# Rescheduling of the top-k attention half: logits issued together, new PSUM banks and SBUF slots for its probabilities and outputs, and the waits that go with them

A Trainium2 kernel in raw Bass, reviewed for correctness before it was run.

## The reference

~~~python
import math
import jax, jax.numpy as jnp
from jax import lax
import numpy as np
D_MODEL = 1024
BATCH = 1
SEQ = 256
DEPTH = 2
CHUNK = 64
Q_BLOCK = 128
SPARSE_Q_BLOCK = 64
D_MIX = D_MODEL
D_A = D_MIX // 2
D_B = D_MIX - D_A
HEAD_DIM = 64
A_HEADS = D_A // HEAD_DIM
B_HEADS = D_B // (2 * HEAD_DIM)
B_VDIM = 2 * HEAD_DIM
IDX_HEADS = 4
IDX_DIM = 64
TOPK_MAX = 256
ROPE_THETA = 500000.0
ROT_DIM = HEAD_DIM // 4
EPS = 1e-6
D_PLE = 256
NEG_INF = -1e30
D_IN = 3 * D_A + IDX_HEADS * IDX_DIM + IDX_DIM + IDX_HEADS + D_A + 4 * D_B
kernel_name = "hybrid_dsa_diffattn_sandwich_ple"
def _rmsnorm(x, g):
    x32 = x.astype(jnp.float32)
    y = x32 * lax.rsqrt(jnp.mean(x32 * x32, axis=-1, keepdims=True) + EPS)
    return (y * g.astype(jnp.float32)).astype(x.dtype)
def _rope_tables(seq, dtype):
    pos = jnp.arange(seq, dtype=jnp.float32)
    inv = ROPE_THETA ** (-jnp.arange(0, ROT_DIM, 2, dtype=jnp.float32) / ROT_DIM)
    ang = pos[:, None] * inv[None, :]
    return jnp.cos(ang).astype(dtype), jnp.sin(ang).astype(dtype)
def _partial_rope(x, cos, sin):
    half = ROT_DIM // 2
    x1 = x[..., :half]
    x2 = x[..., half:ROT_DIM]
    c = cos[None, :, None, :]
    s = sin[None, :, None, :]
    return jnp.concatenate([x1 * c - x2 * s, x2 * c + x1 * s, x[..., ROT_DIM:]], axis=-1)
def _to_blocks(a, blk):
    b, s = a.shape[:2]
    return a.reshape((b, s // blk, blk) + a.shape[2:]).swapaxes(0, 1)
def _from_blocks(a):
    nb, b, blk = a.shape[:3]
    return a.swapaxes(0, 1).reshape((b, nb * blk) + a.shape[3:])
def _split_in(z):
    sizes = (D_A, D_A, D_A, IDX_HEADS * IDX_DIM, IDX_DIM, IDX_HEADS, D_A,
             B_HEADS * 2 * HEAD_DIM, B_HEADS * 2 * HEAD_DIM, B_HEADS * B_VDIM, D_B)
    offs = [int(o) for o in np.cumsum(sizes)[:-1]]
    return jnp.split(z, offs, axis=-1)
def _dsa_attention(q, k, v, qi, ki, wi, top_k):
    seq = q.shape[1]
    spos = jnp.arange(seq, dtype=jnp.int32)
    ki32 = ki.astype(jnp.float32)
    def block(args):
        qb, qib, wib, tpos = args
        limit = (tpos // CHUNK + 1) * CHUNK
        dots = jnp.einsum('bqhd,bsd->bqhs', qib.astype(jnp.float32), ki32) * (IDX_DIM ** -0.5)
        iscore = jnp.einsum('bqhs,bqh->bqs', jax.nn.relu(dots), wib.astype(jnp.float32))
        adm = spos[None, :] < limit[:, None]
        iscore = jnp.where(adm[None], iscore, -jnp.inf)
        _, idx = lax.top_k(iscore, top_k)
        valid = idx < limit[None, :, None]
        kg = jax.vmap(lambda kk, ii: kk[ii])(k, idx)
        vg = jax.vmap(lambda vv, ii: vv[ii])(v, idx)
        logits = jnp.einsum('bqhd,bqkhd->bhqk', qb, kg).astype(jnp.float32) * (HEAD_DIM ** -0.5)
        logits = jnp.where(valid[:, None], logits, NEG_INF)
        probs = jax.nn.softmax(logits, axis=-1).astype(v.dtype)
        return jnp.einsum('bhqk,bqkhd->bqhd', probs, vg)
    out = lax.map(block, (_to_blocks(q, SPARSE_Q_BLOCK), _to_blocks(qi, SPARSE_Q_BLOCK),
                          _to_blocks(wi, SPARSE_Q_BLOCK), spos.reshape(-1, SPARSE_Q_BLOCK)))
    out = _from_blocks(out)
    return out.reshape(out.shape[0], seq, -1)
def _diff_attention(q, k, v, lam, lam_init, sub_g):
    seq = q.shape[1]
    spos = jnp.arange(seq, dtype=jnp.int32)
    schunk = spos // CHUNK
    def block(args):
        qb, tpos = args
        allowed = schunk[None, :] <= (tpos // CHUNK)[:, None]
        logits = jnp.einsum('bqhcd,bshcd->bchqs', qb, k).astype(jnp.float32) * (HEAD_DIM ** -0.5)
        logits = jnp.where(allowed, logits, NEG_INF)
        probs = jax.nn.softmax(logits, axis=-1)
        attn = (probs[:, 0] - lam * probs[:, 1]).astype(v.dtype)
        return jnp.einsum('bhqs,bshe->bqhe', attn, v)
    out = _from_blocks(lax.map(block, (_to_blocks(q, Q_BLOCK), spos.reshape(-1, Q_BLOCK))))
    out = _rmsnorm(out, sub_g) * (1.0 - lam_init)
    return out.reshape(out.shape[0], seq, -1)
def setup_inputs(seed: int = 0) -> dict:
    key = jax.random.key(seed)
    ks = jax.random.split(key, 14)
    f32 = jnp.float32
    def nrm(k, shape, scale):
        return jax.random.normal(k, shape, f32) * scale
    return {
        "x": nrm(ks[0], (BATCH, SEQ, D_MODEL), 1.0),
        "p": nrm(ks[1], (DEPTH, BATCH, SEQ, D_PLE), 1.0),
        "pre_norm_g": 1.0 + nrm(ks[2], (DEPTH, D_MODEL), 0.02),
        "w_in": nrm(ks[3], (DEPTH, D_MODEL, D_IN), D_MODEL ** -0.5),
        "w_out": nrm(ks[4], (DEPTH, D_MIX, D_MODEL), D_MIX ** -0.5),
        "post_norm_g": 1.0 + nrm(ks[5], (DEPTH, D_MODEL), 0.02),
        "lambda_q1": nrm(ks[6], (DEPTH, HEAD_DIM), 0.1),
        "lambda_k1": nrm(ks[7], (DEPTH, HEAD_DIM), 0.1),
        "lambda_q2": nrm(ks[8], (DEPTH, HEAD_DIM), 0.1),
        "lambda_k2": nrm(ks[9], (DEPTH, HEAD_DIM), 0.1),
        "subln_g": 1.0 + nrm(ks[10], (DEPTH, B_VDIM), 0.02),
        "w_ple_gate": nrm(ks[11], (DEPTH, D_MODEL, D_MODEL), D_MODEL ** -0.5),
        "w_ple_proj": nrm(ks[12], (DEPTH, D_PLE, D_MODEL), D_PLE ** -0.5),
        "ple_norm_g": 1.0 + nrm(ks[13], (DEPTH, D_MODEL), 0.02),
    }
def reference(x, p, pre_norm_g, w_in, w_out, post_norm_g, lambda_q1, lambda_k1, lambda_q2,
              lambda_k2, subln_g, w_ple_gate, w_ple_proj, ple_norm_g):
    bsz, seq, _ = x.shape
    top_k = min(TOPK_MAX, seq // 4)
    cos, sin = _rope_tables(seq, x.dtype)
    for i in range(DEPTH):
        h = _rmsnorm(x, pre_norm_g[i])
        z = h @ w_in[i]
        qa, ka, va, qi, ki, wi, ga, qb, kb, vb, gb = _split_in(z)
        qa = _partial_rope(qa.reshape(bsz, seq, A_HEADS, HEAD_DIM), cos, sin)
        ka = _partial_rope(ka.reshape(bsz, seq, A_HEADS, HEAD_DIM), cos, sin)
        va = va.reshape(bsz, seq, A_HEADS, HEAD_DIM)
        qi = _partial_rope(qi.reshape(bsz, seq, IDX_HEADS, IDX_DIM), cos, sin)
        ki = _partial_rope(ki[:, :, None, :], cos, sin)[:, :, 0, :]
        wi = wi * (IDX_HEADS ** -0.5)
        oa = _dsa_attention(qa, ka, va, qi, ki, wi, top_k)
        qb = _partial_rope(qb.reshape(bsz, seq, B_HEADS * 2, HEAD_DIM), cos, sin).reshape(bsz, seq, B_HEADS, 2, HEAD_DIM)
        kb = _partial_rope(kb.reshape(bsz, seq, B_HEADS * 2, HEAD_DIM), cos, sin).reshape(bsz, seq, B_HEADS, 2, HEAD_DIM)
        vb = vb.reshape(bsz, seq, B_HEADS, B_VDIM)
        lam_init = 0.8 - 0.6 * math.exp(-0.3 * i)
        lam = (jnp.exp(jnp.sum(lambda_q1[i].astype(jnp.float32) * lambda_k1[i].astype(jnp.float32)))
               - jnp.exp(jnp.sum(lambda_q2[i].astype(jnp.float32) * lambda_k2[i].astype(jnp.float32)))
               + lam_init)
        ob = _diff_attention(qb, kb, vb, lam, lam_init, subln_g[i])
        y = jnp.concatenate([oa * jax.nn.silu(ga), ob * jax.nn.silu(gb)], axis=-1) @ w_out[i]
        x = x + _rmsnorm(y, post_norm_g[i])
        gate = jax.nn.sigmoid(x @ w_ple_gate[i])
        e = (p[i] @ w_ple_proj[i]) * gate
        x = x + _rmsnorm(e, ple_norm_g[i])
    return x
_drawn_inputs = setup_inputs
def setup_inputs(seed=0):
    import zlib
    import numpy as np
    out = dict(_drawn_inputs(seed))
    spreads = {}
    factors = {}
    for name, (base, spread) in spreads.items():
        noise = np.random.default_rng([zlib.crc32(name.encode()), seed]).standard_normal(out[name].shape)
        drawn = base * np.exp(spread * noise) if base else spread * noise
        out[name] = __import__('jax').numpy.asarray(drawn.astype(out[name].dtype))
    for name, factor in factors.items():
        out[name] = (out[name] * factor).astype(out[name].dtype)
    return out
~~~

## The kernel before

This version passed the check below.

Parts that the change does not touch are left out, as marked.

~~~python
import math
from contextlib import ExitStack
import concourse.bass as bass
from concourse import mybir
DEPTH, SEQ, D_MODEL, D_PLE = 2, 256, 1024, 256
P = 128
NB = SEQ // P
KT = D_MODEL // P
HEAD = 64
CHUNK = 64
TOPK = min(256, SEQ // 4)
D_HALF = D_MODEL // 2
A_HEADS, B_HEADS, IDX_HEADS = 8, 4, 4
ROT = HEAD // 4
EPS = 1e-6
NEG = -1e30
INADMISSIBLE = -1e38
TAKEN = -3e38
IDX_W = IDX_HEADS * HEAD + HEAD + IDX_HEADS
N = 512
_sizes = [D_HALF, D_HALF, D_HALF, IDX_HEADS * HEAD, HEAD, IDX_HEADS, D_HALF, D_HALF, D_HALF, D_HALF, D_HALF]
_off = [sum(_sizes[:i]) for i in range(len(_sizes))]
COL = dict(QA=_off[0], KA=_off[1], VA=_off[2], IDX=_off[3], GA=_off[6], QB=_off[7], KB=_off[8], VB=_off[9],
           GB=_off[10])
KU = 2
IN_CHUNKS = ["IDX", "QB", "KB", "VB", "QA", "KA", "VA", "GB", "GA"]
UNITS = [("PLE", n, 0, KU, N) for n in range(2)]
for _c in IN_CHUNKS:
    UNITS += [(_c, 0, k, KU, IDX_W if _c == "IDX" else N) for k in range(0, KT, KU)]
WO_K = [4, 6, 0, 2]
for _c in ("WO", "WG"):
    UNITS += [(_c, n, k, KU, N) for n in range(2) for k in (WO_K if _c == "WO" else range(0, KT, KU))]
U = len(UNITS)
FIRST = {}
for _i, _u in enumerate(UNITS):
    FIRST.setdefault(_u[0], _i)
FIRST_OF = {}
for _i, _u in enumerate(UNITS):
    FIRST_OF.setdefault((_u[0], _u[1]), _i)
LAST_OF = {(_u[0], _u[1]): _i for _i, _u in enumerate(UNITS)}
UQ = KT // KU
B0_ORDER = [("PLE", 0), ("PLE", 1)] + [(c, 0) for c in IN_CHUNKS] + [("WO", 0), ("WO", 1), ("WG", 0), ("WG", 1)]
RAW_SLOTS, SLOTS = 5, 10
LENT = range(RAW_SLOTS, RAW_SLOTS + 6)
START = 10
HOLD = 2
LEAD, PACE = 8, 1.75
WARM = 5
UE = KU * N
PLACE = dict(
    lam=15,
    QB=[5, 3],
    KB=[9, 12],
    QA=[25, 29],
    KA=[32, 37],
    S=[12, 15, 18, 34, 42, 43],
    E=[13, 16, 24, 36, 42, 43],
    R=[16, 16, 19, 19, 24, 24, 40, 43, 44, 44, 44, 45],
    PT=[19, 23, 26, 40, 41, 45, 46, 50, 51],
    PV=[20, 25, 28, 42, 52, 52],
    glu=46,
    hv=[21, 27],
    hn=[23, 29],
    topk=[[0, 0, 2, 6, 6, 7, 10, 11], [12, 24, 24, 25, 26, 26, 27, 31]],
    y=[51, 52, 53])
S_WITH = {1: 2, 4: 5}
def layer_steps(L):
    out = []
    def mms(chunk, order, side):
        for i, (u, b) in enumerate(order):
            out.append(("mm", FIRST[chunk] + u, b))
            out.extend(side.get(i, ()))
    both = [(u, b) for u in range(UQ) for b in range(NB)]
    one = lambda b, n=UQ: [(u, b) for u in range(n)]
    ple = [(n, b) for n in range(2) for b in range(NB)]
    t8 = lambda src, b: [("t8", src, b, 0), ("t8", src, b, 1)]
    y8 = lambda b, half: [("t8", "y", b, half)]
    if L == 0:
        i0 = FIRST["IDX"]
        out += [("g8",), ("pT", 0), ("wh", 0), ("gb", 0), ("plo",), ("hp", 0), ("wl", 0), ("hr", 0, 0), ("hr", 0, 1),
                ("wh", 1), ("mm", 0, 0), ("mm", 0, 1), ("gb", 1), ("hg", 0, 0), ("hp", 1), ("hg", 0, 1), ("hr", 1, 0),
                ("emb", 0, 0), ("wl", 1), ("tp", 0, 0), ("emb", 0, 1), ("hr", 1, 1), ("ta", 0, 0), ("tp", 0, 1),
# ... lines 83 to 98 left out
        mms("IDX", one(1), {})
        mms("QB", one(1), {2: [("TI", 1)], 3: [("D",)]})
    mid = [[] for _ in range(7 * len(both))]
    placed = [(PLACE["lam"], ("lam",)), (PLACE["glu"], ("glu", 0))]
    for kind in ("S", "E", "R", "PT", "PV"):
        placed += [(i, (kind, n)) for n, i in enumerate(PLACE[kind])]
    for kind in ("hv", "hn"):
        placed += [(i, (kind, b)) for b, i in enumerate(PLACE[kind])]
    for chunk in ("QB", "KB", "QA", "KA"):
        placed += [(i, ("T", chunk, b)) for b, i in enumerate(PLACE[chunk])]
    for b in range(NB):
        placed += [(i, ("topk", b, r)) for r, i in enumerate(PLACE["topk"][b])]
    placed += [(PLACE["y"][0], ("t8", "y", 0, 1)), (PLACE["y"][1], ("t8", "y", 0, 0)), (PLACE["y"][2], ("ylo", 0))]
    rank = {"glu": 0, "PV": 1, "PT": 2, "T": 3, "S": 4, "E": 5, "hv": 6, "hn": 7, "R": 8, "topk": 9,
            "lam": 10, "t8": 11, "ylo": 12}
    for i, step in sorted(placed, key=lambda q: (q[0], 5.5 if q[1] == ("PV", 3) else rank[q[1][0]], q[1][1:])):
        mid[i].append(step)
    for c, chunk in enumerate(["KB", "VB", "QA", "KA", "VA", "GB"]):
        mms(chunk, one(0) + one(1), dict(enumerate(mid[c * len(both):(c + 1) * len(both)])))
    mms("GA", one(0) + one(1), dict(enumerate(mid[6 * len(both):])))
    mixed = [(u, 0) for u in (0, 1, 2, 3, 4)] + [(u, 1) for u in (0, 1)] + [(u, 0) for u in (5, 6, 7)] \
        + [(u, 1) for u in (2, 3, 4, 5, 6, 7)]
    mms("WO", mixed, {0: y8(1, 1), 3: y8(1, 0), 4: [("ylo", 1), ("post0", 0, 0)], 10: [("post0", 0, 1)], 11: [("post1", 0), ("post0", 1, 0)],
                      14: t8("x", 0) + ([("pT", L + 1)] if L + 1 < DEPTH else [])})
    mms("WG", mixed, {0: [("post0", 1, 1)], 1: [("post1", 1)], 3: t8("x", 1), 4: [("ple0", 0, 0, L), ("psq", 0, 0, L)],
                      10: [("ple0", 0, 1, L), ("psq", 0, 1, L)], 11: [("ple1", 0, L), ("ple0", 1, 0, L)],
                      12: ([("pre", 0, L + 1)] if L + 1 < DEPTH else []) + [("psq", 1, 0, L)]})
    if L + 1 == DEPTH:
        out += [("last", 0), ("last", 1), ("last", 2)]
    return out
def all_steps():
    steps = [(L, s) for L in range(DEPTH) for s in layer_steps(L)]
    pieces = [pos for pos, (L, s) in enumerate(steps) if s[0] == "mm"]
    first_use, last_use = {}, {}
    held = set()
    for i, pos in enumerate(pieces):
        L, (_, u, b) = steps[pos]
        first_use.setdefault(L * U + u, i)
# ... lines 137 to 140 left out
    for g in reversed(range(DEPTH * U)):
        latest[g] = min(first_use[g] - LEAD, latest.get(g + 1, 10 ** 6) - PACE)
    high, low = [[] for _ in steps], [[] for _ in steps]
    at = 0
# ... lines 145 to 157 left out
def build(nc, x, p, pre_norm_g, w_in, w_out, post_norm_g, lambda_q1, lambda_k1, lambda_q2, lambda_k2, subln_g,
          w_ple_gate, w_ple_proj, ple_norm_g, rope, out):
    fp32, f32r, bf16 = mybir.dt.float32, mybir.dt.float32r, mybir.dt.bfloat16
    ALU, ACT, AX = mybir.AluOpType, mybir.ActivationFunctionType, mybir.AxisListType
    STEPS, HIGH, LOW = all_steps()
    ctx = ExitStack()
    with ctx:
        def sb(name, shape, dt=fp32):
            return ctx.enter_context(nc.sbuf_tensor(name, shape, dt))
        def sem(name):
            return ctx.enter_context(nc.semaphore(name))
# ... lines 169 to 223 left out
        proj = [ctx.enter_context(nc.psum_tensor(f"proj{i}", [P, N], fp32)) for i in range(4)]
        sc = [ctx.enter_context(nc.psum_tensor(f"sc{i}", [P, N], fp32)) for i in range(2)]
        tr = ctx.enter_context(nc.psum_tensor("tr", [P, N], fp32))
        pv = ctx.enter_context(nc.psum_tensor("pv", [P, N], fp32))
# ... lines 228 to 288 left out
        Z_ORDER = ["QB", "KB", "QA", "KA"]
        def z_view(chunk, b):
            half = Z_ORDER.index(chunk) % 2
            return work[:, b, half * N:(half + 1) * N]
        tr_steps = [s for s in layer_steps(0) if s[0] in ("TI", "T", "PT")]
        TRN = len(tr_steps)
        QK_WHOLE = [("QB", 0), ("QA", 0)]
        QK_SPLIT = [s[1:] for s in tr_steps if s[0] == "T" and s[1:] not in QK_WHOLE]
        def tr_index(L, s):
            return L * TRN + tr_steps.index(s) + 1
        def s_task(i):
            g, r = divmod(i, 6)
            if r < 2:
                return g, 0, list(range(r, 8, 2)), P
            q, odd = divmod(r - 2, 2)
            return g, 1, [4 * q + odd, 4 * q + odd + 2], SEQ
        def pt_task(n):
            if n < 3:
                si = [0, 2, 4][n]
                _, b, maps, keys = s_task(si)
                return 0, b, [(m // 2, kt, si, j * keys + kt * P)
                              for j, m in enumerate(maps) for kt in range(b + 1)]
            if n < 5:
                return 1, 0, [(h, 0, 6 + h % 2, h // 2 * P) for h in range(4 * (n - 3), 4 * (n - 2))]
            q, j = divmod(n - 5, 2)
            return 1, 1, [(4 * q + 2 * j + odd, kt, 8 + 2 * q + odd, j * SEQ + kt * P)
                          for kt in range(2) for odd in range(2)]
        PT_OF_S = {}
        for n_ in range(9):
            for _, _, s_, _ in pt_task(n_)[2]:
                PT_OF_S[s_] = n_
        PV_TASKS = [[0], [1], [2], [3, 4], [5, 6], [7, 8]]
        PV_OF_PT = {n: m for m, members in enumerate(PV_TASKS) for n in members}
        PV_GROUP = [(0, 0, [0]), (0, 1, [1, 2]), (1, 0, [3]), (1, 1, [4, 5])]
        def s_bank(i):
            return proj[2 + i % 2] if i // 2 in S_WITH.values() else sc[i % 2]
        def pt_slot(n):
            return kT[:, :, :] if n == 8 else pT[:, n % 3, :, :]
        T8_BASE = dict(h=0, y=4, x=8)
        def t8_index(kind, b, half):
            return T8_BASE[kind] + 2 * b + (1 - half if kind == "y" else half)
        NQ = N // 2
        tail_ssq = ssq[:, 1, 1, :]
        tail_bank = [proj[3], tr]
        def tail_cols(q, tile):
            return tile[:, 1, N + q * NQ:N + (q + 1) * NQ]
        def dots_of(b, odd):
            return [tr, pv][odd][:, 0:2 * P] if b == 0 else sc[odd][:, :]
        block = ctx.enter_context(nc.Block())
        @block.sync
        def _(sp):
            def load_x(b):
                sp.dma_start(resid[:, b, :], x[0, b * P:(b + 1) * P, :]).then_inc(x_in[b], 16)
            sp.dma_start(p_raw[:, :, :], p[0, 0].rearrange("(q j) d -> q j d", j=2)).then_inc(p_in[0], 16)
            for g in range(DEPTH * U):
                L, u = divmod(g, U)
                chunk, n, k0, nk, cols = UNITS[u]
                if chunk == "PLE":
                    src = w_ple_proj[L, :, n * N:(n + 1) * N]
                elif chunk == "WO":
                    src = w_out[L, k0 * P:(k0 + nk) * P, n * N:(n + 1) * N]
                elif chunk == "WG":
# ... lines 351 to 369 left out
        def _(pool):
# ... lines 371 to 387 left out
            link(nc.gpsimd.memset(causal[:, :], 0.0))
            nc.gpsimd.memset(causal[0:CHUNK, SEQ - CHUNK:SEQ], NEG).then_inc(const_done, 1)
            rot_user = [None]
            def rope_rows(view, heads, b, done, value):
# ... lines 392 to 460 left out
        def _(act):
            def copy(dst, src, scale=1.0):
                return nc.scalar.activation(dst, src, ACT.Copy, scale=scale)
            def square_resid(L, b):
# ... lines 465 to 467 left out
            def emb_copy(L, n, b):
                wait_sum(act, L, "PLE", n, b)
                if L > 0:
                    act.wait_ge(e_done, (L - 1) * 4 + 2 * b + n + 1)
                copy(emb[:, b, n * N:(n + 1) * N], proj[bank_of("PLE", n, b, L)][:, :]).then_inc(ple_out, 1)
            def gate_sigmoid(L, chunk, b):
                if chunk == "GA":
# ... lines 475 to 483 left out
            for pos, (L, s) in enumerate(STEPS):
                for g in HIGH[pos]:
                    nk, cols = UNITS[g % U][3:]
                    act.wait_ge(*landed(g))
                    if g == 0:
                        copy(w_hi[:, 0, N:UE], landing(0, UE)[:, N:UE]).then_inc(hi_done, 1)
                        continue
                    if g == 1:
                        copy(w_hi[:, 1, 0:N], landing(1, N)).then_inc(half_hi[1], 1)
                        copy(w_hi[:, 1, N:UE], landing(1, UE)[:, N:UE]).then_inc(hi_done, 1)
                        continue
                    if g >= SLOTS:
                        act.wait_ge(unit_used, g - SLOTS + 1)
                    copy(w_hi[:, g % SLOTS, 0:nk * cols], landing(g, nk * cols)).then_inc(hi_done, 1)
                kind = s[0]
                if kind == "mm":
# ... lines 500 to 513 left out
                    if chunk == "IDX":
                        nqk = 5 * HEAD
                        copy(z_idx[:, b, 0:nqk], ps[:, 0:nqk], r)
                        copy(z_idx[:, b, nqk:nqk + HEAD], ps[:, 4 * HEAD:nqk], r)
                        copy(w_idx[:, b, :], ps[:, nqk:nqk + IDX_HEADS], r).then_inc(idx_out, 1)
                    elif chunk in Z_ORDER:
                        copy(z_view(chunk, b), ps[:, :], r).then_inc(z_out, 1)
                    elif chunk in ("VB", "VA"):
                        if chunk == "VA" and b == 0:
                            act.wait_ge(rope_z, L * 8 + 8)
                        copy(v_all[:, b, int(chunk == "VA"), :], ps[:, :], r).then_inc(v_out, 1)
                    else:
                        gate_sigmoid(L, chunk, b)
# ... lines 527 to 551 left out
                elif kind == "t8":
                    i = t8_index(s[1], s[2], s[3])
                    if s[1] == "y" and s[3] == 0:
                        act.wait_ge(ya_done, L * 2 + s[2] + 1)
                        copy(act_hi[:, s[2], 0:4, :], y_mix[1][s[2]]).then_inc(at_hi, 1)
                        continue
                    act.wait_ge(t8_done, L * 12 + i + 1)
                    copy(act_hi[:, s[2], 4 * s[3]:4 * s[3] + 4, :].rearrange("p k t -> p (k t)"),
                         sc[i % 2][:, :]).then_inc(at_hi, 1)
                elif kind == "TI":
                    b = s[1]
                    act.wait_ge(tr_done, tr_index(L, s))
                    copy(idxT[:, :, b * P:(b + 1) * P], tr[:, 0:3 * P].rearrange("p (j t) -> p j t", j=3))\
                        .then_inc(tr_out, 1)
                elif kind == "T":
                    chunk, b = s[1:]
                    act.wait_ge(tr_done, tr_index(L, s))
                    g, src = int(chunk[1] == "A"), tr[:, :].rearrange("p (j t) -> p j t", j=4)
                    if chunk[0] == "Q" and b == 0:
                        copy(qT[g][:, :, 0:P], src, HEAD ** -0.5).then_inc(tr_out, 1)
                    elif chunk[0] == "Q":
                        copy(q_hi[:, :, :], src, HEAD ** -0.5).then_inc(qk_hi_done, 1)
                    else:
                        if b == 0:
                            copy(kT[:, :, :], src)
                        copy(k_hi[:, :, b * P:(b + 1) * P], src).then_inc(qk_hi_done, 1)
                elif kind == "D":
                    for i in range(4):
                        b, odd = divmod(i, 2)
                        act.wait_ge(dots_done, L * 4 + i + 1)
                        nc.scalar.activation(probs[:, i, 0:2 * P * (b + 1)], dots_of(b, odd), ACT.Relu,
                                             scale=HEAD ** -0.5 * IDX_HEADS ** -0.5).then_inc(relu_done, 1)
                elif kind == "E":
                    for i in (2 * s[1], 2 * s[1] + 1):
                        g, b, maps, keys = s_task(i)
                        act.wait_ge(max_done, L * 12 + i + 1)
                        for j, m in enumerate(maps):
                            last = nc.scalar.activation(probs[:, i % 4, j * keys:(j + 1) * keys],
                                                        probs[:, i % 4, j * keys:(j + 1) * keys], ACT.Exp,
                                                        bias=neg_max[:, i % 2, j:j + 1], scale=-1.0,
                                                        accum_out=row_sum[:, g, b, m:m + 1])
                        last.then_inc(exp_done, 1)
                elif kind == "PT":
                    n = s[1]
                    act.wait_ge(tr_done, tr_index(L, s))
                    if 3 <= n < 8:
                        act.wait_ge(pv_done, L * 6 + PV_OF_PT[n - 3] + 1)
                    copy(pt_slot(n).rearrange("p t q -> p (t q)"), tr[:, :]).then_inc(tr_out, 1)
                elif kind == "PV":
                    for g, b, members in PV_GROUP:
                        if g == 0 and s[1] == members[-1]:
                            act.wait_ge(pv_done, L * 6 + members[-1] + 1)
                            act.wait_ge(mix_done, L * 3 + (1 if b == 0 else 3))
                            for h in range(B_HEADS):
                                last = nc.scalar.activation(y_mix[0][b][:, h, :], pv[:, h * P:(h + 1) * P],
                                                            ACT.Square, scale=row_rec[:, 0, b, 2 * h:2 * h + 1],
                                                            accum_out=ssq_h[:, b, h:h + 1])
                            last.then_inc(sqh_done, 1)
                        elif g == 1 and s[1] == members[-1]:
                            act.wait_ge(pv_done, L * 6 + members[-1] + 1)
                            copy(y_mix[1][b], pv[:, :].rearrange("p (j t) -> p j t", j=4)).then_inc(pv_out, 1)
                elif kind == "post0":
                    b, n = s[1:]
                    wait_sum(act, L, "WO", n, b)
                    if b == 1:
                        act.wait_ge(sq_done[1], L * 4 + n + 1)
                    nc.scalar.activation(gate[:, n, :], proj[bank_of("WO", n, b)][:, :], ACT.Square,
                                         scale=D_MODEL ** -0.5, accum_out=ssq[:, 1, b, n:n + 1]).then_inc(sq_done[1], 1)
                elif kind == "ple0":
                    b, n, M = s[1:]
                    wait_sum(act, M, "WG", n, b)
                    half = work[:, b, n * N:(n + 1) * N]
                    nc.scalar.activation(half, proj[bank_of("WG", n, b)][:, :], ACT.Sigmoid).then_inc(wg_sig, 1)
                elif kind == "psq":
                    b, n, M = s[1:]
                    half = work[:, b, n * N:(n + 1) * N]
                    act.wait_ge(e_done, M * 4 + 2 * b + n + 1)
                    if 2 * b + n:
# ... lines 630 to 632 left out
                elif kind == "last" and s[1] == 0:
                    for q in range(2):
                        act.wait_ge(tail_sum, q + 1)
                        nc.scalar.activation(tail_cols(q, work), tail_bank[q][:, 0:NQ], ACT.Sigmoid)\
                            .then_inc(wg_sig, 1)
                elif kind == "last" and s[1] == 1:
                    act.wait_ge(sq_done[2], L * 4 + 3)
                    for q in range(2):
                        act.wait_ge(e_done, L * 4 + 4 + q)
                        nc.scalar.activation(gate[:, 1, q * NQ:(q + 1) * NQ], tail_cols(q, work), ACT.Square,
                                             scale=D_MODEL ** -0.5, accum_out=tail_ssq[:, q:q + 1])\
                            .then_inc(sq_done[2], 1)
# ... lines 645 to 648 left out
        def _(dve):
# ... lines 650 to 672 left out
            for pos, (L, s) in enumerate(STEPS):
# ... lines 674 to 682 left out
                if kind in ("mm", "glu"):
# ... lines 684 to 690 left out
                    if L == 0:
                        dve.wait_ge(rstd_done[0], b + 1)
                        nc.vector.scalar_tensor_tensor(gate[:, b, :], proj[bank_of(chunk, n, b)][:, :],
                                                       rstd[:, 0, b:b + 1], gate[:, b, :], ALU.mult, ALU.mult)\
                            .then_inc(glu_done, 1)
                    else:
                        nc.vector.tensor_tensor(gate[:, b, :], proj[bank_of(chunk, n, b)][:, :], gate[:, b, :],
                                                ALU.mult).then_inc(glu_done, 1)
                    dve.wait_ge(glu_done, i)
                    if g == 0:
                        dve.wait_ge(pv_out, L * 4 + b + 1)
                        nc.vector.tensor_tensor(y_mix[0][b], y_mix[0][b],
                                                gate[:, b, :].rearrange("p (j t) -> p j t", j=4), ALU.mult)\
# ... lines 704 to 717 left out
                elif kind == "g8":
                    dve.wait_ge(g8_tr, 1)
                    nc.vector.tensor_copy(g8T[:, :], sc[0][:, 0:KT]).then_inc(g8_done, 1)
                    dve.wait_ge(*landed(0))
                    nc.vector.tensor_copy(w_hi[:, 0, 0:N], landing(0, N)).then_inc(half_hi[0], 1)
# ... lines 723 to 738 left out
                elif kind == "tl":
# ... lines 740 to 742 left out
                    nc.vector.tensor_tensor(act_lo[:, b, 4 * half:4 * half + 4, :].rearrange("p k t -> p (k t)"),
                                            sc[half][:, :], cols.bitcast(fp32), ALU.subtract).then_inc(at_lo, 1)
                elif kind == "t8":
                    i = t8_index(s[1], s[2], s[3])
                    if s[1] == "y" and s[3] == 0:
                        b = s[2]
                        dve.wait_ge(pv_out, L * 4 + 2 + b + 1)
                        dve.wait_ge(t8_done, L * 12 + i + 1)
                        nc.vector.tensor_tensor(y_mix[1][b], y_mix[1][b],
# ... lines 752 to 764 left out
                elif kind == "T" and s[1:] not in QK_WHOLE:
# ... lines 766 to 772 left out
                    else:
                        ins = nc.vector.tensor_tensor(k_lo[:, :, b * P:(b + 1) * P], src,
                                                      k_hi[:, :, b * P:(b + 1) * P].bitcast(fp32), ALU.subtract)
                    ins.then_inc(tr_out, 1)
                elif kind == "D":
                    for b in range(NB):
# ... lines 779 to 802 left out
                elif kind == "S":
                    for i in (2 * s[1], 2 * s[1] + 1):
# ... lines 805 to 810 left out
                        elif i - 4 in PT_OF_S:
                            dve.wait_ge(tr_done, tr_index(L, ("PT", PT_OF_S[i - 4])))
                        else:
                            dve.wait_ge(mix_done, L * 3 + (i - 4) // 2 + 1)
# ... lines 815 to 819 left out
                        for j in range(len(maps)):
                            ins = nc.vector.tensor_tensor_reduce(
                                out=probs[:, i % 4, j * keys:(j + 1) * keys], in0=s_bank(i)[:, j * keys:(j + 1) * keys],
                                in1=mask, scale=-1.0, scalar=-TAKEN, op0=ALU.add, op1=ALU.min,
                                accum_out=neg_max[:, i % 2, j:j + 1])
                        ins.then_inc(max_done, 1)
                elif kind == "R":
                    i = s[1]
# ... lines 828 to 852 left out
                elif kind == "hn":
# ... lines 854 to 858 left out
                    for h in range(B_HEADS):
                        ins = nc.vector.scalar_tensor_tensor(
                            y_mix[0][b][:, h, :], pv[:, h * P:(h + 1) * P],
                            scale_h[:, b, h:h + 1], g_sub[:, :], ALU.mult, ALU.mult)
                    ins.then_inc(pv_out, 1)
                elif kind == "lam":
                    lambda_of(L)
# ... lines 866 to 913 left out
                elif kind == "ple1":
# ... lines 915 to 917 left out
                    for n in range(2):
                        cols = slice(n * N, (n + 1) * N)
                        nc.vector.scalar_tensor_tensor(resid[:, b, cols], e_g[b][:, cols], rstd[:, 2, b:b + 1],
                                                       resid[:, b, cols], ALU.mult, ALU.add).then_inc(x2_done, 1)
        @block.tensor
        def _(pe):
            def wait_bank(L, chunk, n, b):
# ... lines 925 to 931 left out
                    pe.wait_ge(ple_out, L * 4 + 2 + b + 1)
                elif chunk == "KB":
                    pe.wait_ge(idx_out, L * 2 + b + 1)
                elif chunk == "VB":
                    pe.wait_ge(z_out, L * 8 + 2 + b + 1)
                elif chunk == "QA":
                    pe.wait_ge(v_out, L * 4 + b + 1)
                elif chunk == "KA":
                    pe.wait_ge(z_out, L * 8 + 4 + b + 1)
                elif chunk == "VA":
                    pe.wait_ge(z_out, L * 8 + 6 + b + 1)
                elif chunk == "GB":
                    pe.wait_ge(v_out, L * 4 + 2 + b + 1)
                elif chunk == "GA":
                    pe.wait_ge(max_done, L * 12 + 12)
                elif chunk == "WO":
                    pe.wait_ge(glu_done, L * 4 + 2 * b + n + 1)
                else:
                    pe.wait_ge(wo_scaled, L * 4 + 2 * b + n + 1)
            def wait_tr(L, s):
                i = tr_index(L, s)
                if i > 1:
                    pe.wait_ge(tr_out, i - 1)
            def opening_bank(u, b):
                chunk, n, k0, nk, cols = UNITS[u]
                return proj[bank_of(chunk, n, b, 0)][:, 0:cols]
            def high_part(u, b):
                chunk, n, k0, nk, cols = UNITS[u]
                pe.wait_ge(hi_done, u + 1)
                pe.wait_ge(at_hi, t8_index("h", b, k0 // 4) + 1)
                for k in range(nk):
                    nc.tensor.matmul(opening_bank(u, b), act_hi[:, b, k0 + k, :], w_hi[:, u, k * cols:(k + 1) * cols],
                                     start=(u == FIRST_OF[chunk, n] and k == 0), stop=False)
            def rest_part(u, b):
# ... lines 966 to 970 left out
                for k in range(nk):
                    nc.tensor.matmul(opening_bank(u, b), (p_lo if chunk == "PLE" else act_lo)[:, b, k0 + k, :],
                                     w_hi[:, u, k * cols:(k + 1) * cols], start=False, stop=False)
            def logits(L, n, g, b, keys):
                for j in range(N // keys):
                    for part in range(1 if b == 0 else 3):
                        for odd in range(2):
                            m = s_task(2 * n + odd)[2][j]
                            rows = slice(odd * HEAD, (odd + 1) * HEAD)
                            if b == 0:
                                q, k = qT[g][rows, m // 2, 0:P], kT[rows, m // 2, :]
# ... lines 982 to 1001 left out
            for pos, (L, s) in enumerate(STEPS):
# ... lines 1003 to 1078 left out
                elif kind == "g8":
                    pe.wait_ge(g8_in, 16)
                    nc.tensor.transpose(sc[0][:, 0:KT], g8[:, :], ident[0:KT, 0:KT]).then_inc(g8_tr, 1)
                elif kind == "gb":
                    half = s[1]
# ... lines 1084 to 1089 left out
                elif kind == "pT":
                    m = s[1]
                    pe.wait_ge(p_in[m], 16)
                    if m > 0:
                        pe.wait_ge(pv_out, m * 4)
                    tokens = (pv if m else sc[1])[:, :].rearrange("p (b k q j) -> p b k q j", b=NB, k=D_PLE // P, j=2)
                    for j in range(2):
# ... lines 1097 to 1100 left out
                elif kind == "t8":
# ... lines 1102 to 1112 left out
                    if i in (4, 5):
                        pe.wait_ge(max_done, L * 12 + 7 + i)
                    elif L * 12 + i >= 2:
                        pe.wait_ge(at_lo, L * 12 + i - 1)
                    for j in range(4):
# ... lines 1118 to 1122 left out
                        else:
                            tile = resid[:, b, k * P:(k + 1) * P]
                        last = nc.tensor.transpose(sc[i % 2][:, j * P:(j + 1) * P], tile, ident[:, :])
                    last.then_inc(t8_done, 1)
                elif kind == "TI":
# ... lines 1128 to 1130 left out
                    for j in range(3):
                        last = nc.tensor.transpose(tr[:, j * P:(j + 1) * P], z_idx[:, b, j * P:(j + 1) * P],
                                                   ident[:, :])
                    last.then_inc(tr_done, 1)
                elif kind == "T":
# ... lines 1136 to 1141 left out
                    for j in range(4):
                        last = nc.tensor.transpose(tr[:, j * P:(j + 1) * P], z[:, j * P:(j + 1) * P], ident[:, :])
                    last.then_inc(tr_done, 1)
                elif kind == "D":
                    pe.wait_ge(tr_out, tr_index(L, ("TI", 1)))
                    pe.wait_ge(at_lo, L * 12 + 4)
                    for b in range(NB):
                        keys = (b + 1) * P
                        for j in range(2):
                            for odd in range(2):
                                rows = slice(odd * HEAD, (odd + 1) * HEAD)
                                ins = nc.tensor.matmul(dots_of(b, odd)[:, j * keys:(j + 1) * keys],
                                                       idxT[rows, j, b * P:(b + 1) * P], idxT[rows, 2, 0:keys],
                                                       start=True, stop=True)
                                if j == 1:
                                    ins.then_inc(dots_done, 1)
                elif kind == "S" and s[1] not in S_WITH.values():
                    g, b, _, keys = s_task(2 * s[1])
                    keys_from = ("KB" if g == 0 else "KA", b)
                    if b == 0:
                        pe.wait_ge(qk_hi_done, L * 6 + QK_SPLIT.index(keys_from) + 1)
                    else:
                        pe.wait_ge(tr_out, tr_index(L, ("T",) + keys_from))
                    if s[1] == 0:
                        pe.wait_ge(relu_done, L * 4 + 4)
                    else:
                        pe.wait_ge(max_done, L * 12 + {1: 2, 3: 4, 4: 8}[s[1]])
                    logits(L, s[1], g, b, keys)
                    if s[1] == 1:
                        pe.wait_ge(z_out, L * 8 + 2)
                        logits(L, 2, g, b, keys)
                    elif s[1] == 4:
                        pe.wait_ge(max_done, L * 12 + 6)
                        logits(L, 5, g, b, keys)
                elif kind == "PT":
                    n = s[1]
                    g, b, tiles = pt_task(n)
                    wait_tr(L, s)
                    if g == 0:
                        pe.wait_ge(mix_done, L * 3 + n + 1)
                    else:
                        pe.wait_ge(exp_done, L * 12 + tiles[1][2] + 1)
                    for j, (h, kt, si, col) in enumerate(tiles):
                        last = nc.tensor.transpose(tr[:, j * P:(j + 1) * P], probs[:, si % 4, col:col + P],
                                                   ident[:, :])
                    last.then_inc(tr_done, 1)
                elif kind == "PV":
                    m = s[1]
                    g, b, _ = pt_task(PV_TASKS[m][0])
                    pe.wait_ge(v_out, L * 4 + 2 * g + b + 1)
                    if m == 0:
                        pe.wait_ge(p_lo_done, L + 1)
                    for gi, (_, _, members) in enumerate(PV_GROUP):
                        if gi and m == members[0]:
                            pe.wait_ge(pv_out, L * 4 + gi)
                    pe.wait_ge(tr_out, tr_index(L, ("PT", PV_TASKS[m][-1])))
                    for n, j, (h, kt, si, col) in [(n, j, tile) for n in PV_TASKS[m]
                                                   for j, tile in enumerate(pt_task(n)[2])]:
                        if g == 0:
                            last = nc.tensor.matmul(pv[:, h * P:(h + 1) * P], pt_slot(n)[:, j, :],
                                                    v_all[:, kt, 0, h * P:(h + 1) * P], start=(kt == 0),
                                                    stop=(kt == b))
                        else:
                            rows = slice(h % 2 * HEAD, (h % 2 + 1) * HEAD)
                            last = nc.tensor.matmul(pv[rows, h // 2 * P:(h // 2 + 1) * P],
                                                    v_all[:, kt, 1, h * HEAD:(h + 1) * HEAD], pt_slot(n)[:, j, :],
                                                    start=(kt == 0), stop=(kt == b), skip_group_check=True)
                    last.then_inc(pv_done, 1)
_INS = ["x", "p", "pre_norm_g", "w_in", "w_out", "post_norm_g", "lambda_q1", "lambda_k1", "lambda_q2", "lambda_k2",
        "subln_g", "w_ple_gate", "w_ple_proj", "ple_norm_g"]
def kernel(**inputs):
    import numpy as _np
    import concourse.bacc as _bacc
    from concourse import mybir as _mybir
    from concourse.bass_utils import run_bass_kernel_spmd as _run
    nc = _bacc.Bacc("TRN2", target_bir_lowering=False, num_devices=1)
    arrays, args = {}, []
    for name in _INS:
        a = _np.ascontiguousarray(inputs[name])
        arrays[f"in_{name}_dram"] = a
        args.append(nc.dram_tensor(f"in_{name}_dram", a.shape, _mybir.dt.from_np(a.dtype), kind="ExternalInput").ap())
    f32 = _np.float32
    inv = f32(500000.0) ** (-_np.arange(0, ROT, 2, dtype=f32) / f32(ROT))
    angle = _np.arange(SEQ, dtype=f32)[:, None] * inv[None, :]
    table = _np.concatenate([_np.cos(angle), _np.cos(angle), -_np.sin(angle), _np.sin(angle)], axis=1).astype(f32)
    arrays["rope_dram"] = table
    args.append(nc.dram_tensor("rope_dram", table.shape, _mybir.dt.float32, kind="ExternalInput").ap())
    args.append(nc.dram_tensor("out_0_dram", (1, SEQ, D_MODEL), _mybir.dt.float32, kind="ExternalOutput").ap())
    build(nc, *args)
    r = _run(nc, [arrays], core_ids=[0])
    return r.results[0]["out_0_dram"]
~~~

## The change

The change moves the logits of the second attention group (S steps 3, 4 and 5) into one TensorE burst. Step 3 goes to the `pv` and `tr` banks so that `sc` and `proj[2..3]` are free for steps 4 and 5. The softmax, transpose and value-product steps move later to match, with extra transposed-probability slots in `kT` and `work` so that three value products can run back to back at slot 52. `PV` task 3 accumulates in `proj[1]`, and the waits on bank reuse are rewritten for the new owners.

~~~diff
--- before.py
+++ after.py
@@ -52,19 +52,19 @@
     QB=[5, 3],
     KB=[9, 12],
     QA=[25, 29],
     KA=[32, 37],
-    S=[12, 15, 18, 34, 42, 43],
-    E=[13, 16, 24, 36, 42, 43],
-    R=[16, 16, 19, 19, 24, 24, 40, 43, 44, 44, 44, 45],
-    PT=[19, 23, 26, 40, 41, 45, 46, 50, 51],
-    PV=[20, 25, 28, 42, 52, 52],
+    S=[12, 15, 18, 39, 40, 45],
+    E=[13, 16, 24, 39, 42, 46],
+    R=[16, 16, 19, 19, 24, 24, 45, 45, 47, 47, 49, 49],
+    PT=[19, 23, 26, 43, 44, 46, 47, 50, 51],
+    PV=[20, 25, 28, 52, 52, 52],
     glu=46,
     hv=[21, 27],
     hn=[23, 29],
     topk=[[0, 0, 2, 6, 6, 7, 10, 11], [12, 24, 24, 25, 26, 26, 27, 31]],
     y=[51, 52, 53])
-S_WITH = {1: 2, 4: 5}
+S_WITH = {1: [2], 3: [4, 5]}
 def layer_steps(L):
     out = []
     def mms(chunk, order, side):
         for i, (u, b) in enumerate(order):
@@ -110,9 +110,9 @@
         placed += [(i, ("topk", b, r)) for r, i in enumerate(PLACE["topk"][b])]
     placed += [(PLACE["y"][0], ("t8", "y", 0, 1)), (PLACE["y"][1], ("t8", "y", 0, 0)), (PLACE["y"][2], ("ylo", 0))]
     rank = {"glu": 0, "PV": 1, "PT": 2, "T": 3, "S": 4, "E": 5, "hv": 6, "hn": 7, "R": 8, "topk": 9,
             "lam": 10, "t8": 11, "ylo": 12}
-    for i, step in sorted(placed, key=lambda q: (q[0], 5.5 if q[1] == ("PV", 3) else rank[q[1][0]], q[1][1:])):
+    for i, step in sorted(placed, key=lambda q: (q[0], rank[q[1][0]], q[1][1:])):
         mid[i].append(step)
     for c, chunk in enumerate(["KB", "VB", "QA", "KA", "VA", "GB"]):
         mms(chunk, one(0) + one(1), dict(enumerate(mid[c * len(both):(c + 1) * len(both)])))
     mms("GA", one(0) + one(1), dict(enumerate(mid[6 * len(both):])))
@@ -320,11 +320,19 @@
         PV_TASKS = [[0], [1], [2], [3, 4], [5, 6], [7, 8]]
         PV_OF_PT = {n: m for m, members in enumerate(PV_TASKS) for n in members}
         PV_GROUP = [(0, 0, [0]), (0, 1, [1, 2]), (1, 0, [3]), (1, 1, [4, 5])]
         def s_bank(i):
-            return proj[2 + i % 2] if i // 2 in S_WITH.values() else sc[i % 2]
+            if i // 2 == 3:
+                return [pv, tr][i % 2]
+            return proj[2 + i % 2] if i // 2 in (2, 5) else sc[i % 2]
         def pt_slot(n):
-            return kT[:, :, :] if n == 8 else pT[:, n % 3, :, :]
+            if n < 6:
+                return pT[:, n % 3, :, :]
+            if n == 6:
+                return kT[:, :, :]
+            return work[:, n - 7, 0:N].rearrange("p (t q) -> p t q", t=4)
+        def pv_bank(m):
+            return proj[1] if m == 3 else pv
         T8_BASE = dict(h=0, y=4, x=8)
         def t8_index(kind, b, half):
             return T8_BASE[kind] + 2 * b + (1 - half if kind == "y" else half)
         NQ = N // 2
@@ -593,9 +601,9 @@
                         last.then_inc(exp_done, 1)
                 elif kind == "PT":
                     n = s[1]
                     act.wait_ge(tr_done, tr_index(L, s))
-                    if 3 <= n < 8:
+                    if 3 <= n < 6:
                         act.wait_ge(pv_done, L * 6 + PV_OF_PT[n - 3] + 1)
                     copy(pt_slot(n).rearrange("p t q -> p (t q)"), tr[:, :]).then_inc(tr_out, 1)
                 elif kind == "PV":
                     for g, b, members in PV_GROUP:
@@ -608,9 +616,9 @@
                                                             accum_out=ssq_h[:, b, h:h + 1])
                             last.then_inc(sqh_done, 1)
                         elif g == 1 and s[1] == members[-1]:
                             act.wait_ge(pv_done, L * 6 + members[-1] + 1)
-                            copy(y_mix[1][b], pv[:, :].rearrange("p (j t) -> p j t", j=4)).then_inc(pv_out, 1)
+                            copy(y_mix[1][b], pv_bank(s[1])[:, :].rearrange("p (j t) -> p j t", j=4)).then_inc(pv_out, 1)
                 elif kind == "post0":
                     b, n = s[1:]
                     wait_sum(act, L, "WO", n, b)
                     if b == 1:
@@ -943,8 +951,10 @@
                 elif chunk == "GB":
                     pe.wait_ge(v_out, L * 4 + 2 + b + 1)
                 elif chunk == "GA":
                     pe.wait_ge(max_done, L * 12 + 12)
+                elif chunk == "WO" and (n, b) == (1, 0):
+                    pe.wait_ge(pv_out, L * 4 + 3)
                 elif chunk == "WO":
                     pe.wait_ge(glu_done, L * 4 + 2 * b + n + 1)
                 else:
                     pe.wait_ge(wo_scaled, L * 4 + 2 * b + n + 1)
@@ -1154,26 +1164,30 @@
                                                        idxT[rows, j, b * P:(b + 1) * P], idxT[rows, 2, 0:keys],
                                                        start=True, stop=True)
                                 if j == 1:
                                     ins.then_inc(dots_done, 1)
-                elif kind == "S" and s[1] not in S_WITH.values():
+                elif kind == "S" and s[1] not in (2, 4, 5):
                     g, b, _, keys = s_task(2 * s[1])
                     keys_from = ("KB" if g == 0 else "KA", b)
                     if b == 0:
                         pe.wait_ge(qk_hi_done, L * 6 + QK_SPLIT.index(keys_from) + 1)
                     else:
                         pe.wait_ge(tr_out, tr_index(L, ("T",) + keys_from))
                     if s[1] == 0:
                         pe.wait_ge(relu_done, L * 4 + 4)
+                    elif s[1] == 1:
+                        pe.wait_ge(max_done, L * 12 + 2)
                     else:
-                        pe.wait_ge(max_done, L * 12 + {1: 2, 3: 4, 4: 8}[s[1]])
+                        pe.wait_ge(pv_out, L * 4 + 2)
+                        pe.wait_ge(tr_out, tr_index(L, ("T", "KA", 1)))
                     logits(L, s[1], g, b, keys)
                     if s[1] == 1:
                         pe.wait_ge(z_out, L * 8 + 2)
                         logits(L, 2, g, b, keys)
-                    elif s[1] == 4:
+                    elif s[1] == 3:
                         pe.wait_ge(max_done, L * 12 + 6)
-                        logits(L, 5, g, b, keys)
+                        for n in S_WITH[3]:
+                            logits(L, n, 1, 1, SEQ)
                 elif kind == "PT":
                     n = s[1]
                     g, b, tiles = pt_task(n)
                     wait_tr(L, s)
@@ -1190,21 +1204,22 @@
                     g, b, _ = pt_task(PV_TASKS[m][0])
                     pe.wait_ge(v_out, L * 4 + 2 * g + b + 1)
                     if m == 0:
                         pe.wait_ge(p_lo_done, L + 1)
-                    for gi, (_, _, members) in enumerate(PV_GROUP):
-                        if gi and m == members[0]:
-                            pe.wait_ge(pv_out, L * 4 + gi)
+                    if m == 3:
+                        pe.wait_ge(glu_done, L * 4 + 2)
+                    elif m:
+                        pe.wait_ge(pv_out, L * 4 + min(m, 2))
                     pe.wait_ge(tr_out, tr_index(L, ("PT", PV_TASKS[m][-1])))
                     for n, j, (h, kt, si, col) in [(n, j, tile) for n in PV_TASKS[m]
                                                    for j, tile in enumerate(pt_task(n)[2])]:
                         if g == 0:
-                            last = nc.tensor.matmul(pv[:, h * P:(h + 1) * P], pt_slot(n)[:, j, :],
+                            last = nc.tensor.matmul(pv_bank(m)[:, h * P:(h + 1) * P], pt_slot(n)[:, j, :],
                                                     v_all[:, kt, 0, h * P:(h + 1) * P], start=(kt == 0),
                                                     stop=(kt == b))
                         else:
                             rows = slice(h % 2 * HEAD, (h % 2 + 1) * HEAD)
-                            last = nc.tensor.matmul(pv[rows, h // 2 * P:(h // 2 + 1) * P],
+                            last = nc.tensor.matmul(pv_bank(m)[rows, h // 2 * P:(h // 2 + 1) * P],
                                                     v_all[:, kt, 1, h * HEAD:(h + 1) * HEAD], pt_slot(n)[:, j, :],
                                                     start=(kt == 0), stop=(kt == b), skip_group_check=True)
                     last.then_inc(pv_done, 1)
 _INS = ["x", "p", "pre_norm_g", "w_in", "w_out", "post_norm_g", "lambda_q1", "lambda_k1", "lambda_q2", "lambda_k2",
~~~

## The check

The check is the build for the chip, then a run in the instruction-level simulator with its race detector on. The run must end, and the outputs must be finite and agree with the reference within bounds. The ways it can end:

A. it passes
B. a data race: two accesses to the same memory (SBUF, PSUM or DRAM) that nothing orders, a PSUM bank conflict among them
C. a semaphore race: a wait that different increments can meet, or an increment or clear that is not ordered with a wait and can change what the wait sees
D. deadlock or hang: instructions wait on each other for ever, whether the build finds the cycle, the simulator stops, or the run times out
E. NaN or inf turns up in an output or on the way
F. wrong values: finite, but they differ from the reference by more than the check allows
G. a read of memory that was never written or still holds another tile's data, or an access out of bounds
H. the build refuses the kernel: no space, an operand or instruction that the hardware rules do not allow, or a check of the builder such as low-precision accumulation
I. the chip stops the program with an error

## The review, before the run

**PV waits on `pv_out` (highest risk).** `pv_out` rises by 4 per layer, in a fixed order:
- `hn` for b=0 gives 1 and `hn` for b=1 gives 2, both on VectorE (`ins.then_inc(pv_out, 1)`).
- ScalarE's copy after PV 3 gives 3, and its copy after PV 5 gives 4.

The readers agree with this: `pv_out, L * 4 + b + 1` for group 0, `L * 4 + 2 + b + 1` for group 1, and `m * 4` in `pT`.

The old loop waited only where `m == members[0]`. With `PV_GROUP = [(0,0,[0]), (0,1,[1,2]), (1,0,[3]), (1,1,[4,5])]`, tasks 1, 3 and 4 waited for 1, 2 and 3. Task 2 did not wait, because it finishes the group that task 1 opened.

The new code is `elif m: pe.wait_ge(pv_out, L * 4 + min(m, 2))`. In layer 0 this gives:
- m=1 needs 1, which `hn` 0 at slot 23 supplies. Fine.
- m=2 needs 2, which only `hn` 1 can supply.
- m=4 and m=5 need 2. Fine.

`hn` 1 reads all four heads of `pv` for b=1. `pt_task(2)` takes `si`=4, maps [4, 6], so PV 2 is what writes heads 2 and 3. `hn` also uses `scale_h`, the per-head scale for the norm. The sums for it come from ScalarE's Square pass, which runs at `s[1] == members[-1]` (2) after `pv_done >= L * 6 + 3`, the increment at the end of PV 2.

So TensorE waits before PV 2 for `hn` 1, `hn` 1 waits for the squares, and the squares wait for PV 2. The count stands at 1. The third increment cannot stand in, because it needs PV 3, which is later in the same TensorE queue. No other visible increment of `pv_out` exists. Everything up to slot 28 is placed as before, so the kernel gets this far in layer 0.

**S3 in `pv` and `tr`.** TensorE waits for `pv_out >= L*4+2` and for `tr_out` of T KA 1, so both banks have been evacuated. PT 3 rewrites `tr` only after `exp_done >= L*12+8`, which implies task 7's maximum has read it. PV 4 comes later in the same queue, after task 6's read. Safe.

**S4 in `sc`, S5 in `proj[2..3]`.** `max_done >= L*12+6` covers tasks 2 to 5, the earlier users. GA still waits for 12. The logits keep ascending order 0 to 5, so in-order counts hold.

**`probs` reuse.** Tasks 10 and 11 wait for PT 4 (slot 44) before S5 (slot 45). Tasks 8 and 9 wait for PT 2 and mix 3. Safe. `neg_max` reuse relies on left-out lines. Tasks 2 and 3 already needed an explicit guard there, so it probably covers 8 to 11 too.

**Transposed-probability slots.** PT 3 to 5 reuse `pT` after PV 0 to 2. PT 6 takes `kT`, last read by S3's logits. PT 7 and 8 take `work[:, b, 0:N]`, free once T QA has run and next written by `post0`, after the WO matmuls of the bank it reads. The shapes rearrange cleanly. The dtype of `work` against `v_all` is not visible, which leaves a small build risk.

**PV 3 in `proj[1]`.** GB b=1 sits there. `glu_done >= L*4+2` frees it, and WO (1,0) waits for `pv_out >= L*4+3`, the copy out of it. Safe.

**Transpose order.** PT 3 still follows T KA 1, so the `tr_index` values are unchanged.

**Numerics.** The products, scales and masks are the same, so nothing new arises.

The place that deserves the least trust is the `min(m, 2)` wait at m=2. A safe form would wait for 1 at both m=1 and m=2 (or not at all at m=2) and for 2 from m=4.

Chances: A 3%, B 3%, C 1%, D 87%, E 0.5%, F 1%, G 0.5%, H 3.5%, I 0.5%.

Forecast: D

## The result

The version deadlocked.

~~~text
DeadlockException: Deadlock detected!
simulate(): machine quiescent with 9 timeline(s) still parked — deadlock:
  core 0 I-114: parked on SemWait { wait: SyncWait { sync_type: semaphore, id: 112, ant_name: Some("lo_done"), wait_mode: sem_ge_imm, wait_value: Some(30), wait_reg: None }, receive_overhead_ns: 0 }
  core 0 I-1535: parked on SemWait { wait: SyncWait { sync_type: semaphore, id: 171, ant_name: Some("sqh_done"), wait_mode: sem_ge_imm, wait_value: Some(2), wait_reg: None }, receive_overhead_ns: 7 }
  core 0 I-1536: parked on DeviceAcquire { device: Engine { engine: DVE, component: WAIT_STAGE }, role: OTHER, parts: DeviceParts { mask: 65535, mode: 0 } }
  core 0 I-1538: parked on DeviceAcquire { device: Engine { engine: DVE, component: WAIT_STAGE }, role: OTHER, parts: DeviceParts { mask: 65535, mode: 0 } }
  core 0 I-1540: parked on DeviceAcquire { device: Engine { engine: DVE, component: WAIT_STAGE }, role: OTHER, parts: DeviceParts { mask: 65535, mode: 0 } }
  core 0 I-2831: parked on SemWait { wait: SyncWait { sync_type: semaphore, id: 170, ant_name: Some("pv_out"), wait_mode: sem_ge_imm, wait_value: Some(2), wait_reg: None }, receive_overhead_ns: 12 }
  core 0 I-362: parked on SemWait { wait: SyncWait { sync_type: semaphore, id: 172, ant_name: Some("varh_done"), wait_mode: sem_ge_imm, wait_value: Some(2), wait_reg: None }, receive_overhead_ns: 35 }
  core 0 I-364: parked on DeviceAcquire { device: Engine { engine: Pool, component: WAIT_STAGE }, role: OTHER, parts: DeviceParts { mask: 65535, mode: 0 } }
  core 0 I-685: parked on SemWait { wait: SyncWait { sync_type: semaphore, id: 169, ant_name: Some("pv_done"), wait_mode: sem_ge_imm, wait_value: Some(3), wait_reg: None }, receive_overhead_ns: 4 }
  Core 0: ACT waits for PE, PE waits for ACT.
  Core 0: ACT is stuck at I-685 (EventSemaphore, just before kernel.py:614): pv_done (Sem169) is 2 and must be >= 3. PE I-2835 (Matmult, kernel.py:1216) would add 1, but comes 4 instructions after I-2831, where PE is stuck; 9 more instructions would add to it.
  Core 0: PE is stuck at I-2831 (EventSemaphore, just before kernel.py:1216): pv_out (Sem170) is 1 and must be >= 2. ACT I-795 (Activation, kernel.py:471) would add 1, but comes 75 instructions after I-685, where ACT is stuck; 6 more instructions would add to it.
  Core 0: DVE is stuck at I-1535 (TensorScalarPtr, kernel.py:859): sqh_done (Sem171) is 1 and must be >= 2. ACT I-689 (Activation, kernel.py:614) would add 1, but comes 4 instructions after I-685, where ACT is stuck; 2 more instructions would add to it.
[cut]
~~~

## The repair

A later version passed the same check. Against the failing version:

~~~diff
--- before.py
+++ after.py
@@ -1201,20 +1201,20 @@
                     last.then_inc(tr_done, 1)
                 elif kind == "PV":
                     m = s[1]
                     g, b, _ = pt_task(PV_TASKS[m][0])
                     pe.wait_ge(v_out, L * 4 + 2 * g + b + 1)
                     if m == 0:
                         pe.wait_ge(p_lo_done, L + 1)
                     if m == 3:
                         pe.wait_ge(glu_done, L * 4 + 2)
-                    elif m:
-                        pe.wait_ge(pv_out, L * 4 + min(m, 2))
+                    elif m in (1, 4):
+                        pe.wait_ge(pv_out, L * 4 + (1 if m == 1 else 2))
                     pe.wait_ge(tr_out, tr_index(L, ("PT", PV_TASKS[m][-1])))
                     for n, j, (h, kt, si, col) in [(n, j, tile) for n in PV_TASKS[m]
                                                    for j, tile in enumerate(pt_task(n)[2])]:
                         if g == 0:
                             last = nc.tensor.matmul(pv_bank(m)[:, h * P:(h + 1) * P], pt_slot(n)[:, j, :],
                                                     v_all[:, kt, 0, h * P:(h + 1) * P], start=(kt == 0),
                                                     stop=(kt == b))
                         else:
                             rows = slice(h % 2 * HEAD, (h % 2 + 1) * HEAD)
~~~

## Why

**The lines.** The fault is in TensorE's `PV` branch. The change replaced the loop over `PV_GROUP` with a `glu_done` wait for task 3 and, for the other tasks after 0:

`elif m: pe.wait_ge(pv_out, L * 4 + min(m, 2))`

The old loop waited only where `gi and m == members[0]`, that is at tasks 1, 3 and 4. Task 2 is the second member of `(0, 1, [1, 2])` and had no wait on `pv_out`. The new line gives it one: with L=0 and m=2, `min(2, 2)` asks for `pv_out` of at least 2.

**Code order.**
- On TensorE, `PV` 2 (slot 28) waits for `pv_out` before it issues its matmuls. The last one carries `last.then_inc(pv_done, 1)`.
- On ScalarE, the `PV` 2 step first waits with `act.wait_ge(pv_done, L * 6 + members[-1] + 1)`, which is 3. Then come the four Squares, the last of which increments `sqh_done`.
- On VectorE, `hv` 1 (slot 27) comes before `hn` 1 (slot 29), which holds `ins.then_inc(pv_out, 1)`, the second increment of the layer.

**Who waits for whom.** TensorE waits for `hn` 1. VectorE cannot reach `hn` 1, because it is parked on `sqh_done` of 2. The Squares that raise it wait for `pv_done` of 3. That increment is on the matmuls behind TensorE's own wait.

**The counts in the message.** `pv_done` is 2, from tasks 0 and 1. `pv_out` is 1, from `hn` 0. `sqh_done` is 1. The supplier I-2835 "comes 4 instructions after I-2831", which fits the four tiles of `pt_task(2)`. I-689 comes four after I-685, which fits the four heads.

The tool lists ACT I-795 as a source for `pv_out`. Line 471 is the shared `copy`, and the only ScalarE copies that increment `pv_out` are those after `PV` 3 and `PV` 5. Both need later TensorE work, so neither could free TensorE.

**The repair.** `elif m in (1, 4)` with `(1 if m == 1 else 2)` takes the wait away from task 2. This cures the cycle and does not merely silence the check. Task 1's wait for 1 already places `hn` 0's read before the next group overwrites `pv`. No reader of group (0, 1) comes between `PV` 1 and `PV` 2, because ScalarE waits for `pv_done` of 3. The wait at task 2 therefore protected nothing. The repaired version passed with the race detector on.

Removing the wait at m=5 has nothing to do with the fault. `PV` 5 follows `PV` 4 on the same queue and asked for the same value 2. The waits at m=1 and m=4 keep their values.

The repair touches nothing else, so the new banks, the transposed-probability slots, the placement and the WO wait stand as changed and passed.

**Not settled.** The source of line 859, where VectorE is parked, is left out. That it is `hv` 1 follows from its place just before the `hn` branch and from the sums it waits for. The entry on `varh_done`, I-362, is probably Pool's and looks like a link between `hv` and `hn`, but its lines are left out too. The waiter on `lo_done` is most likely a bystander. Layer 1 would meet the same cycle, with 6 in place of 2, but the failing version never got there.

## On a chip

The same instructions would hang a chip: each engine runs its own stream, and no instruction outside the cycle can raise `pv_out` to 2. This rests on the code's queue order and on the Trainium skill, "Debugging Trainium Hangs", which lists an unsatisfiable set of semaphore waits as a cause of kernel hangs. Not run on a chip.

## The review in hindsight

The review was right and named the faulty line. The deciding step was to list every increment of `pv_out` in order, evaluate `min(m, 2)` for each task, and ask what supplies the second increment. It then followed `hn` 1 back through the Square sums to `pv_done >= L * 6 + 3`, "the increment at the end of PV 2". It also ruled out the next candidate: "the third increment cannot stand in, because it needs PV 3". The stuck values 1 and 2 match its count.

The safe form it offered, "or not at all at m=2", is the repair for that task. It shortened the middle of the chain to "`hn` 1 waits for the squares". In the run VectorE was parked earlier, at an instruction that also waits for `sqh_done`, with another instruction, probably Pool's, waiting on `varh_done`. That does not alter the cycle, and the lines in between are left out.

## What to carry to other kernels

When a wait that was tied to the first member of a group becomes a formula over all members, evaluate it for every member. No member may wait for a reader that needs that member's own group finished.

For each new wait value, find the exact increment that supplies it and trace what that increment itself waits for. If the trail returns to an instruction behind the wait on the same in-order queue, and no other increment can make up the value, the kernel deadlocks. A semaphore fed by several engines may list other sources, so check whether they too lie behind the cycle.
